# A change to a kernel

A Trainium2 kernel in raw Bass. Each change is traced through the code before it is run; then its result is given, and at the end why.

## The inputs

From the reference program:

~~~python
D_MODEL = 1024
BATCH = 1
SEQ = 512
DEPTH = 2
N_A = max(1, DEPTH // 2)
N_B = DEPTH - N_A
HGRN_HEADS = 8
HGRN_DK = D_MODEL // HGRN_HEADS
HGRN_DV = D_MODEL // HGRN_HEADS
HGRN_FDIM = HGRN_HEADS * HGRN_DK
HGRN_CHUNK = 16
SB_HEADS = 8
SB_HEAD_DIM = 128
SB_DIM = SB_HEADS * SB_HEAD_DIM
SB_QBLOCK = 128
PEER_HEADS = 4
PEER_NKEYS = 128
PEER_N = PEER_NKEYS * PEER_NKEYS
PEER_DK = 256
PEER_TOPK = 16
PEER_TOKEN_BLOCK = 128
NORM_EPS = 1e-6
DEPTH_2 = 1
H_A = 4
DK_A = 128
DV_A = 128
W_A = H_A * DV_A
CONV_W = 4
CHUNK = 64
H_B = 4
R_KV = 128
DV_B = 128
W_B = H_B * DV_B
H_IDX = 8
D_IDX = 64
TOPK_MAX = 256
Q_BLOCK = 128
N_BUCKETS = 32
MAX_EXACT = 16
MAX_DIST = 128
EPS = 1e-6
SPLITS = (3 * W_A, W_A, H_A, H_A, H_B * R_KV, R_KV, W_B, H_IDX * D_IDX, D_IDX, H_IDX)
SPLIT_OFFSETS = (3072 // 2, 2048, 2052, 2056, 2568, 2696, 3208, 3720, 3784)
D_IN = 3792
_drawn_inputs = setup_inputs
def setup_inputs(seed=0):
    out = dict(first_inputs(seed))
    for name, value in second_inputs(seed + 1).items():
        if name != "x":
            out[name + "_2"] = value
    return out
def setup_inputs(seed=0):
    import zlib
    import numpy as np
    out = dict(_drawn_inputs(seed))
    spreads = {}
    factors = {'norm_mix_g': 5.547,
     'norm_ffn_g': 11.333,
     'hgrn_lb_logits': 3.596,
     'hgrn_onorm_g': 7.281,
     'kv_ada_b': 5.399,
     'kv_norm_g': 7.911,
     'final_norm_g': 2.695,
     'b_ada_2': 4.402,
     'g_gdn_2': 27.914,
     'g_kv_2': 8.0,
     'rel_bias_2': 2.828,
     'g_post_2': 10.834}
    for name, (base, spread) in spreads.items():
        noise = np.random.default_rng([zlib.crc32(name.encode()), seed]).standard_normal(out[name].shape)
        drawn = base * np.exp(spread * noise) if base else spread * noise
        out[name] = __import__('jax').numpy.asarray(drawn.astype(out[name].dtype))
    for name, factor in factors.items():
        out[name] = (out[name] * factor).astype(out[name].dtype)
    return out
~~~

## The kernel

This version passes the check below. Parts that the changes do not touch are left out, as marked.

~~~python
from contextlib import ExitStack
import concourse.bass as bass
from concourse import mybir
P = 128
T = 512
NT = T // P
D = 1024
ND = D // P
H = 8
CH = 16
NCH = P // CH
EPS = 1e-6
PH = 4
TOPK = 16
NKEYS = 128
NEXP = NKEYS * NKEYS
SLOTS = PH * TOPK
HA = 4
HB = 4
HI = 8
NSEL = 128
NB = 32
ZR = T + P
LEVELS = 7
NEG = -1.0e30
LOW = -3.0e38
WCOLS = 512
NRING = 3
# ... lines 29 to 35 stand in the diff
U32 = mybir.dt.uint32
ALU = mybir.AluOpType
ACT = mybir.ActivationFunctionType
AX = mybir.AxisListType
VEC = {}
_at = 0
for _name, _n in (("c", 8), ("c_2", 8), ("bias", 136), ("mix_g", 16), ("ffn_g", 16), ("kv_g", 8), ("lb", 16),
                  ("onorm_g", 8), ("pre_g", 8), ("conv", 48), ("gdn_g", 1), ("post_g", 8)):
    VEC[_name] = (_at, _n)
    _at += _n
NVEC = _at
MOD0, MOD1, MODK, MOD2, NMOD = 0, 48, 96, 112, 136
C_ID, C_ONE, C_GE, C_LE, C_LEV = 0, 1, 2, 3, 4
NCONST = C_LEV + LEVELS
class Chain:
    def __init__(self, eng, sem):
        self.eng, self.sem, self.n = eng, sem, 0
    def __call__(self, ins, but=0):
        self.n += 1
        ins.then_inc(self.sem, 1)
        if self.n > but:
            self.eng.wait_ge(self.sem, self.n - but)
# ... lines 58 to 73 left out
def build(nc, io, out, ctx):
    uses = {}
    def sbuf(stack, name, shape, dt=F32):
        uses[name] = uses.get(name, 0) + 1
        if uses[name] > 1:
            name = f"{name}_{uses[name]}"
        return stack.enter_context(nc.sbuf_tensor(name, shape, dt))
    spent = []
    def sems(stack, *names):
        some = [nc.alloc_semaphore(name=n) for n in names]
        stack.callback(spent.extend, some)
        return some
# ... lines 86 to 89 left out
    ps = ctx.enter_context(nc.psum_tensor("ps", [P, 8, 512], F32))
# ... lines 91 to 96 left out
    xT = sbuf(ctx, "xT", [P, ND, T])
    rows = sbuf(ctx, "rows", [P, 5, D])
    ring = sbuf(ctx, "ring", [P, NRING, ND, WCOLS])
    ident, ones = const[:, C_ID, :], const[:, C_ONE, :]
# ... lines 101 to 110 left out
    w_loaded = sems(ctx, *[f"w_loaded{i}" for i in range(NRING)])
    w_parts = []
    for i, s in enumerate(slabs):
        w_parts.append(16 * len(s[2]) + (w_parts[i - NRING] if i >= NRING else 0))
    def load_slab(eng, i):
# ... lines 116 to 118 left out
        src = io[name] if layer is None else io[name][layer]
        src = src.rearrange("(k p) n -> p k n", p=P)
        to = 0
        for a, n in parts:
            eng.dma_start(ring[:, i % NRING, :, to:to + n], src[:, :, a:a + n]).then_inc(w_loaded[i % NRING], 16)
            to += n
    def slab(i):
        return ring[:, i % NRING]
    vslabs = vector_plan()
    v_loaded = sems(ctx, *[f"v_loaded{i}" for i in range(NVRING)])
    def load_vslab(eng, i):
        if i < len(vslabs):
            name, layer, c = vslabs[i]
            src = io[name] if layer is None else io[name][layer]
            eng.dma_start(vring[:, i % NVRING], src.rearrange("(k p) n -> p k n", p=P)[:, :, c:c + VCOLS]).then_inc(
                v_loaded[i % NVRING], 16)
    NBANK = 6
    def project(name, slab_jobs, vectors=(), after=None, beside=None):
        jobs = [(i, job) for i, js in slab_jobs for job in js]
        order = {e: [n for n in range(len(jobs)) if jobs[n][1][1] == e] for e in ("act", "dve")}
# ... lines 139 to 142 left out
        with ExitStack() as st:
            filled, vector_done, part_sum, act_out, dve_out, dve_step, act_step = sems(
                st, *[name + x for x in ("_filled", "_vector", "_part_sum", "_act_out", "_dve_out", "_dve_step", "_act_step")])
            psums = sbuf(st, name + "_psums", [P, NPART, VCOLS]) if nv else None
            taken = {"act": act_out, "dve": dve_out}
            with nc.Block(no_gpsimd_drain=True) as block:
                @block.sync
                def _(sp):
                    for i, _ in slab_jobs:
                        n = last_job[i]
                        sp.wait_ge(filled, n + 1)
                        sp.wait_ge(taken[jobs[n][1][1]], order[jobs[n][1][1]].index(n) + 1)
                        load_slab(sp, i + NRING)
                    if nv and not jobs:
                        sp.wait_ge(part_sum, ND * (nv - 1))
# ... lines 158 to 160 left out
                def _(pool):
                    for m in range(nv):
                        pool.wait_ge(part_sum, ND * (m + 1))
                        load_vslab(pool, v0 + m + NVRING)
                @block.tensor
                def _(pe):
                    def vector_sums(a, b):
                        for m in range(a, b):
                            pe.wait_ge(part_sum, ND * (m + 1))
# ... lines 170 to 175 left out
                    for n, (i, (mms, eng, evac)) in enumerate(jobs):
                        if i != seen:
                            pe.wait_ge(w_loaded[i % NRING], w_parts[i])
                            seen = i
                        bank = ps[:, n % NBANK, :]
                        if n >= NBANK:
                            m = n - NBANK
                            e = jobs[m][1][1]
                            pe.wait_ge(taken[e], order[e].index(m) + 1)
# ... lines 185 to 203 left out
                def _(dve):
                    step = Chain(dve, dve_step)
                    def vector_parts(a, b):
                        for m in range(a, b):
# ... lines 208 to 212 left out
                            acc = psums[:, m % NPART, :]
                            for k in range(ND):
                                one, part = cond[:, k:k + 1], vring[:, i % NVRING, k, :]
# ... lines 216 to 249 left out
    def copy_out(dst):
        def evac(eng, bank, step):
            src = bank[:, :dst.free_size()] if len(dst.shape) == 2 else bank.rearrange("p (a b) -> p a b", b=dst.shape[2])
# ... lines 253 to 256 left out
    def func_out(dst, func, scale=1.0):
# ... lines 258 to 260 left out
    def norm_to_xT(name, mods, work=None):
        with ExitStack() as st:
# ... lines 263 to 269 left out
            with nc.Block(no_gpsimd_drain=True) as block:
                @block.scalar
                def _(act):
# ... lines 273 to 278 left out
                    for k in range(0, ND, 2):
                        act.wait_ge(turned, k + 1)
                        for i, (to, _, _, shift) in enumerate(mods):
                            nc.scalar.activation(to[:, k, :], ps[:, k, :], ACT.Identity, bias=shift[:, k:k + 1],
                                                 scale=norm_a[:, i, k:k + 1]).then_inc(act_out, 1)
# ... lines 284 to 311 left out
        def make(t, c0, tmp):
            def evac(eng, bank, step):
                step(eng.tensor_tensor(tmp[:, :], bank[:, :WCOLS], rows[:, row, c0:c0 + WCOLS], ALU.mult))
                return eng.tensor_tensor(h[:, t, c0:c0 + WCOLS], h[:, t, c0:c0 + WCOLS], tmp[:, :], ALU.add)
            return evac
        return make
    def project_back(name, key, row):
        with ExitStack() as st:
            tmp = sbuf(st, name + "_tmp", [P, WCOLS])
            make = add_gated(row)
            first = first_of[key]
# ... lines 323 to 328 left out
        nc.scalar.activation(x, x, ACT.Exp, scale=-0.5).then_inc(root_out, 1)
# ... lines 330 to 349 left out
    def make_rows():
        with ExitStack() as st:
            gp = sbuf(st, "gp", [P, ND])
            spread = sbuf(st, "spread", [P, 2, ND, P])
            diag_ready, summed, row_out, gp_ready = sems(st, "diag_ready", "summed", "row_out", "gp_ready")
# ... lines 355 to 382 left out
    def hgrn(q_all, f_all, v_all, g_all):
# ... lines 384 to 390 left out
        with stk:
# ... lines 392 to 397 left out
            NR = len(reach)
            qg, state, scores, kend = (tl[n] for n in names[12:])
# ... lines 400 to 414 left out
            with nc.Block(no_gpsimd_drain=True) as block:
                @block.scalar
                def _(act):
                    act.wait_ge(gates_ready, 1)
                    for t, k in schedule:
# ... lines 420 to 424 left out
                        elif k == EXPS:
# ... lines 426 to 429 left out
                            nc.scalar.activation(ke[p], ke[p], ACT.Exp).then_inc(exp_ready, 1)
                        elif k == TURN and t < NT - 1:
# ... lines 432 to 434 left out
                            nc.scalar.activation(kend, bank2(2), ACT.Copy).then_inc(kend_out, 1)
                        elif k == OUT:
                            act.wait_ge(o_done, t + 1)
                            nc.scalar.activation(o[t], bank2(4), ACT.Copy).then_inc(o_out, 1)
# ... lines 439 to 442 left out
                def _(pe):
                    for t, k in schedule:
                        p = t % 2
                        if REACH <= k < REACH + NCH:
# ... lines 447 to 450 left out
                            for a in range(H):
                                keys = CH * (c + 1)
# ... lines 453 to 455 left out
                            mm.then_inc(scored, 1)
# ... lines 457 to 464 left out
                        elif k == OUT:
# ... lines 466 to 470 left out
                            for a in range(H):
                                dst = ps[:, 4 + a // 4, P * (a % 4):P * (a % 4) + P]
# ... lines 473 to 484 left out
                def _(dve):
# ... lines 486 to 496 left out
                    for t, k in schedule:
                        p = t % 2
                        el = els[:, p]
                        if k == CUM:
# ... lines 501 to 505 left out
                            last = chunks(cum)[:, :, :, CH - 1:CH]
# ... lines 507 to 517 left out
                        elif REACH <= k <= REACH + NCH:
                            c = k - REACH
                            dst, src = reach[c % NR], reach[(c - 1) % NR]
# ... lines 521 to 524 left out
                            if c >= NR:
                                dve.wait_ge(scored, NCH * t + c - NR + 1)
# ... lines 527 to 535 left out
                        elif k == TURN:
                            dve.wait_ge(scored, NCH * (t + 1))
                            if t:
                                dve.wait_ge(o_done, t)
                            vec_e.copy_predicated(scores, upto.unsqueeze(1).broadcast_to([P, H, P]), bank2(0)).then_inc(masked, 1)
# ... lines 541 to 548 left out
                            else:
                                dve.sem_inc(qg_ready, 1)
# ... lines 551 to 569 left out
    def peer(l, row):
        with ExitStack() as st:
            xk = sbuf(st, "xk", [P, NT, D])
            norm_to_xT(f"p{l}", [(xT, v("ffn_g", 8 * l, 8), mod[:, 48 * l + 32:48 * l + 40], mod[:, 48 * l + 24:48 * l + 32])], work=xk)
            qr = sbuf(st, "qr", [P, 2 * PH, T])
            f = first_of[f"peer_q{l}"]
            keys = sbuf(st, "keys", [P, 2 * PH, NKEYS])
            sc = rows[:, 0, :].rearrange("p (g n) -> p g n", g=2 * PH)
            hot = sbuf(st, "hot", [P, SLOTS, TOPK])
            cand = hot[:].rearrange("p (h k) i -> p h (k i)", h=PH)
            iota16 = sbuf(st, "iota16", [P, TOPK])
            top = sbuf(st, "top", [P, 2 * PH, TOPK])
            topi = sbuf(st, "topi", [P, 2 * PH, TOPK], U32)
            topf = sbuf(st, "topf", [P, 2 * PH, TOPK])
            best = sbuf(st, "best", [P, PH, TOPK])
            flat = sbuf(st, "flat", [P, PH, TOPK], U32)
            part_i = sbuf(st, "part_i", [P, SLOTS], U32)
            part_f = sbuf(st, "part_f", [P, SLOTS])
# ... lines 588 to 610 stand in the diff
                def take():
                    if t == 0:
# ... lines 613 to 619 stand in the diff
                    last = len(some) - 1
                    for i, (vals, best_v, best_i) in enumerate(some):
                        step(ve.max(best_v[:, 0:8], vals), but=last)
                    for i, (vals, best_v, best_i) in enumerate(some):
                        step(ve.max_index(best_i[:, 0:8], best_v[:, 0:8], vals), but=last)
                    for i, (vals, best_v, best_i) in enumerate(some):
                        step(ve.match_replace(vals, best_v[:, 0:8], vals, LOW), but=last)
                    for i, (vals, best_v, best_i) in enumerate(some):
                        step(ve.max(best_v[:, 8:16], vals), but=last)
                    for i, (vals, best_v, best_i) in enumerate(some):
                        step(ve.max_index(best_i[:, 8:16], best_v[:, 8:16], vals), but=last - i)
                square = [P, TOPK, TOPK]
                def halves(a):
                    top16([(sc[:, g, :], top[:, g, :], topi[:, g, :]) for g in (2 * a, 2 * a + 1)])
                def pairs(a):
                    step(ve.tensor_copy(topf[:, 2 * a:2 * a + 2, :], topi[:, 2 * a:2 * a + 2, :]), but=1)
                    step(ve.tensor_tensor(cand[:, a, :].rearrange("p (i j) -> p i j", j=TOPK),
                                          top[:, 2 * a, :].unsqueeze(2).broadcast_to(square),
                                          top[:, 2 * a + 1, :].unsqueeze(1).broadcast_to(square), ALU.add))
                    top16([(cand[:, a, :], best[:, a, :], flat[:, a, :])])
                def name(a):
                    own = slice(TOPK * a, TOPK * a + TOPK)
                    for s, dst in ((0, e1), (1, e2)):
                        if s == 0:
                            step(ve.tensor_scalar(part_i[:, own], flat[:, a, :], 4, None, ALU.logical_shift_right))
                        else:
                            step(ve.tensor_scalar(part_i[:, own], flat[:, a, :], TOPK - 1, None, ALU.bitwise_and))
                        step(ve.tensor_copy(part_f[:, own], part_i[:, own]))
                        step(ve.tensor_tensor(hot[:, own, :], part_f[:, own].unsqueeze(2).broadcast_to(square),
                                              iota16[:].unsqueeze(1).broadcast_to(square), ALU.is_equal))
                        step(ve.tensor_tensor(hot[:, own, :], hot[:, own, :], topf[:, 2 * a + s, :].unsqueeze(1).broadcast_to(square),
                                              ALU.mult))
# ... lines 652 to 829 stand in the diff
        total = sum(wide)
        with ExitStack() as st:
            z, e, sp_ = (sbuf(st, "sb_" + x, [P, 2, total]) for x in ("z", "e", "sp"))
            keep = sbuf(st, "sb_keep", [P, total], I32)
            (made, z_out, keep_ready, small, logs, sp_ready, cs_done, z_sum, weights, o_done, o_out, dve_s, act_s) = sems(
                st, *["sb_s_" + x for x in ("made", "z_out", "keep", "small", "logs", "sp", "cs", "sum", "weights",
                                            "o_done", "o_out", "dve", "act")])
            def strip(b, n, m=None):
                m = n if m is None else m
                a = off[n] + P * (m - n)
                bank, at = a // 512, a % 512
                return ps[:, b + bank, at:at + wide[m]]
            def part(x, n, m=None):
# ... lines 843 to 846 left out
            with nc.Block(no_gpsimd_drain=True) as block:
                @block.tensor
                def _(pe):
                    def products(a):
# ... lines 851 to 855 left out
                        mm.then_inc(made, 1)
# ... lines 857 to 882 left out
                def _(act):
                    def finish(a):
                        act.wait_ge(z_sum, a + 1)
                        nc.scalar.activation(e[:, a % 2], e[:, a % 2], ACT.Exp).then_inc(weights, 1)
                    def take(a):
                        act.wait_ge(o_done, a + 1)
                        nc.scalar.activation(xT[:, a, :], ps[:, 6 + a % 2, :], ACT.Copy).then_inc(o_out, 1)
                    for a in range(H):
# ... lines 891 to 895 left out
                        nc.scalar.activation(sp_[:, a % 2], sp_[:, a % 2], ACT.Exp, scale=-1.0).then_inc(small, 1)
# ... lines 897 to 906 left out
                def _(dve):
# ... lines 908 to 913 left out
                    def take(a):
                        dve.wait_ge(made, a + 1)
                        if a >= 2:
                            dve.wait_ge(z_sum, a - 1)
                        nc.vector.copy_predicated(z[:, a % 2], keep[:], three(0)).then_inc(z_out, 1)
# ... lines 919 to 922 left out
                    def total_z(a):
# ... lines 924 to 926 left out
                        nc.vector.tensor_tensor(e[:, a % 2], z[:, a % 2], three(3), ALU.subtract).then_inc(z_sum, 1)
# ... lines 928 to 933 left out
    def second_block():
        with ExitStack() as st:
# ... lines 936 to 938 left out
            loaded, squared, root_in, root_mid, root_out = sems(st, "fn_loaded", "fn_squared", "fn_root_in", "fn_root_mid", "fn_root_out")
            with nc.Block(no_gpsimd_drain=True) as block:
                @block.sync
                def _(sp):
                    sp.dma_start(frow[:], io["rowvec"][0:1, 0:D].broadcast_to([P, D])).then_inc(loaded, 16)
# ... lines 944 to 951 left out
                def _(dve):
                    dve.wait_ge(squared, NT)
                    nc.vector.tensor_scalar(ss[:], ss[:], 1.0 / D, EPS, ALU.mult, ALU.add).then_inc(root_in, 1)
# ... lines 955 to 959 left out
        with ExitStack() as st:
# ... lines 961 to 965 left out
            with ExitStack() as st2:
# ... lines 967 to 976 left out
                brow_stored, bias_loaded = sems(st2, "brow_stored", "bias_loaded")
# ... lines 978 to 985 left out
    def in_second(qkv, z_a, z_b, ba, q_b, iq, ik, ckv, ckvT, iw, score, raw, tap, wik, gain_b, bias, brow, scratch,
# ... lines 987 to 1045 left out
        with ExitStack() as st:
            made, squared, normed, ckv_turned, dve_s, root_in, root_mid, root_out = sems(
# ... lines 1048 to 1097 left out
    def search(st, iq, ik, iw, score, njobs):
        rel = sbuf(st, "rel", [P, 2, T])
        m8 = sbuf(st, "m8", [P, NT, 8])
        pair_made, rel_out, rel_used, best8, dve_s = sems(st, "pair_made", "rel_out", "rel_used", "best8", "search_dve")
        pairs = [(t, a) for t in range(1, NT) for a in range(HI)]
        PER = 3
        FIRST = len(pairs) // PER
# ... lines 1105 to 1259 left out
    def delta(qkv, z_a, ba, gain_b):
        with ExitStack() as st:
# ... lines 1262 to 1334 left out
            MIX = LAST + 1
# ... lines 1336 to 1339 left out
            with nc.Block(no_gpsimd_drain=True) as block:
                @block.tensor
                def _(pe):
# ... lines 1343 to 1350 left out
                    for t, k in schedule:
# ... lines 1352 to 1407 left out
                                mm = nc.tensor.matmul(bank(t, 0)[:, a, :], tl["at"][:, a, :], tl["vn"][:, a, :], start=(t == 0),
                                                      stop=True)
# ... lines 1410 to 1415 left out
                        elif MIX <= k < MIX + 4:
                            part, half = (k - MIX) // 2, (k - MIX) % 2
# ... lines 1418 to 1425 left out
                def _(act):
                    nc.scalar.preload_act_table_set("natural_log_exp_and_others")
                    for t, k in schedule:
# ... lines 1429 to 1464 left out
                        elif k in (MIX + 1, MIX + 3):
                            part = (k - MIX) // 2
# ... lines 1467 to 1480 left out
                def _(dve):
# ... lines 1482 to 1487 left out
                    for t, k in schedule:
# ... lines 1489 to 1522 left out
                            ve.tensor_tensor(tl["at"], bank(t, 0), tl["decay"], ALU.mult)
                            ve.tensor_tensor(tl["qnT"], tl["qnT"], tl["erow"], ALU.mult)
                        elif k == EYE:
                            dve.wait_ge(sg["y"], L * u + 1)
                            ve.tensor_tensor(tl["xn"], eye, bank(t, 1), ALU.subtract).then_inc(sg["x"], 1)
# ... lines 1528 to 1532 left out
                        elif k in LEVEL and LEVEL[k][0] == "z":
# ... lines 1534 to 1538 left out
                            ve.tensor_tensor(tl["xt"], tl["xt"], bank(t, 0), ALU.subtract).then_inc(sg["x"], 1)
# ... lines 1540 to 1560 left out
                        elif k == MSUM:
# ... lines 1562 to 1564 left out
                            ve.tensor_scalar(one, one, 1.0 / D, EPS, ALU.mult, ALU.add).then_inc(sg["root_in"], 1)
                        elif k == FINAL:
                            dve.wait_ge(sg["root_out"], 3 * u + 3)
                            halves = [x.rearrange("p h x -> p (h x)") for x in (tl["lt"], tl["decay"])]
# ... lines 1569 to 1573 left out
                            ve.tensor_tensor(h[:, t, 512:1024], h[:, t, 512:1024], halves[1], ALU.add).then_inc(sg["ready"], 1)
    def first_loads():
        with ExitStack() as st:
            e = sbuf(st, "pre_e", [P, 2, 16])
            m = sbuf(st, "pre_m", [P, H])
            loaded, h_loaded, shifted, powers, dve_s, act_s = sems(
                st, "loaded", "h_loaded", "shifted", "powers", "pre_dve", "pre_act")
            with nc.Block(no_gpsimd_drain=True) as block:
                @block.sync
                def _(sp):
                    sp.dma_start(vec[:], io["vec"]).then_inc(loaded, 16)
                    sp.dma_start(const[:], io["const"]).then_inc(loaded, 16)
                    sp.dma_start(imask[:], io["imask"]).then_inc(loaded, 16)
                    sp.dma_start(h[:], io["x"][0].rearrange("(t p) d -> p t d", p=P)).then_inc(h_loaded, 16)
                    sp.wait_ge(loaded, 48)
                    sp.wait_ge(h_loaded, 16)
# ... lines 1590 to 1594 left out
                def _(act):
                    act.wait_ge(loaded, 48)
                    nc.scalar.activation(e[:, 0, :], v("c", 0, 16), ACT.Exp, scale=-1.0).then_inc(powers, 1)
                    act.wait_ge(shifted, 1)
                    nc.scalar.activation(e[:, 1, :], e[:, 1, :], ACT.Exp).then_inc(powers, 1)
                @block.vector
                def _(dve):
# ... lines 1602 to 1604 left out
                    nc.vector.tensor_tensor(
                        e[:, 1, :].rearrange("p (a b) -> p a b", b=H), v("lb").rearrange("p (a b) -> p a b", b=H),
                        m[:].unsqueeze(1).broadcast_to([P, 2, H]), ALU.subtract).then_inc(shifted, 1)
# ... lines 1608 to 1616 left out
    with ExitStack() as st:
# ... lines 1618 to 1621 left out
        with ExitStack() as st_v:
# ... lines 1623 to 1628 left out
            first = 2 * D // VCOLS
# ... lines 1630 to 1632 left out
            for part, i in enumerate(range(first_of["hgrn_in"], first_of["hgrn_out"])):
                if part < 4:
                    dst, func = (q_all, ACT.Silu) if part < 2 else (f_all, ACT.Sigmoid)
# ... lines 1636 to 1662 left out
                                        for t in range(NT)]) for g in range(2)]
                        + [(fq + g, [(by_column(P * j, xq), "act",
                                      func_out(qs_all[:, 4 * g + j, :], ACT.Copy, float(P) ** -0.5))
                                     for j in range(4)]) for g in range(2)])
            stick_breaking(k_all, vs_all, qs_all)
    project_back("sb_out", "sb_out", 2)
    peer(1, 3)
    recycle()
    second_block()
def kernel(**inputs):
    import numpy as np
    import concourse.bacc as bacc
    from concourse.bass_utils import run_bass_kernel_spmd
    a = {k: np.ascontiguousarray(x) for k, x in inputs.items()}
# ... lines 1677 to 1683 stand in the diff
             "lb": cols(a["hgrn_lb_logits"], 16), "onorm_g": cols(a["hgrn_onorm_g"], 8), "pre_g": cols(a["g_pre_2"], 8),
             "conv": cols(a["conv_w_2"], 48), "gdn_g": cols(a["g_gdn_2"], 1), "post_g": cols(a["g_post_2"], 8)}
# ... lines 1686 to 1691 stand in the diff
    nc = bacc.Bacc("TRN2", target_bir_lowering=False, num_devices=1)
    io = {k: nc.dram_tensor("in_" + k, x.shape, mybir.dt.from_np(x.dtype), kind="ExternalInput").ap()
          for k, x in arrays.items()}
    out = nc.dram_tensor("out", (1, T, D), F32, kind="ExternalOutput").ap()
    program(nc, io, out)
    r = run_bass_kernel_spmd(nc, [{"in_" + k: x for k, x in arrays.items()}], core_ids=[0])
    return r.results[0]["out"]
def shape_constants(np):
    p, f = np.arange(P)[:, None], np.arange(P)[None, :]
    const = [p == f, np.ones((P, P)), p >= f, p <= f]
    for k in range(LEVELS):
        b = 1 << k
        const.append((p // (2 * b) == f // (2 * b)) & (p // b % 2 == 0) & (f // b % 2 == 1))
    dist = np.maximum(T - 1 - np.arange(ZR), 0)
# ... lines 1706 to 1711 left out
~~~

## The check

Each version is built for the chip and then run in the instruction-level simulator with its race detector on. The run must end, and the outputs must be finite and agree with the reference within bounds. A version can fail by a data race, a semaphore race, a deadlock, NaN or inf, wrong values, a read of memory that it has not written, or a refusal by the build. The simulator fills memory that was never written with NaN and refuses most reads of bytes that still belong to an earlier tile.

## Change 1, to the kernel above

~~~diff
--- before.py
+++ after.py
@@ -29,7 +29,7 @@
 VCOLS = 256
 NVRING = 3
 NPART = 8
-GRING = 12
+GRING = 6
 NDIAG = 3
 F32 = mybir.dt.float32
 I32 = mybir.dt.int32
@@ -588,23 +588,36 @@
             e1 = sbuf(st, "e1", [P, SLOTS])
             e2 = sbuf(st, "e2", [P, SLOTS])
             psum4 = sbuf(st, "psum4", [P, PH])
-            idx = sbuf(st, "idx", [P, NT, SLOTS], U32)
-            gate = sbuf(st, "gate", [P, NT, SLOTS])
-            hid = sbuf(st, "hid", [P, SLOTS])
-            w = sbuf(st, "w", [P, SLOTS])
+            idx = sbuf(st, "idx", [P, 2, SLOTS], U32)
+            gate = sbuf(st, "gate", [P, 2, SLOTS])
+            hid = sbuf(st, "hid", [P, 2, SLOTS])
+            gelu_of = sbuf(st, "gelu", [P, NDIAG])
+            weight_of = sbuf(st, "w", [P, NDIAG])
             acc = sbuf(st, "acc", [P, D])
-            got = sbuf(st, "got", [P, GRING, D])
+            got = sbuf(st, "got", [P, GRING, 2, D])
             diag = sbuf(st, "diag", [P, NDIAG, P])
             landed = sems(st, *[f"landed{l}_{i}" for i in range(GRING)])
-            (keys_loaded, back, back_out, q_filled, q_out, scored, taken, routed, used_dve, used_pe, hid_ready, act_done, w_ready, diag_ready,
-             sum_out, best_ready, exps, dve_s, iota_ready) = sems(st, *[f"peer{l}_" + x for x in (
-                "keys", "back", "back_out", "q_filled", "q_out", "scored", "taken", "routed", "used_dve", "used_pe", "hid", "gelu", "w", "diag",
-                "sum_out", "best", "exps", "dve", "iota")])
-            tables = [io["peer_u"].rearrange("l n d -> (l n) d"), io["peer_v"].rearrange("l n d -> (l n) d")]
-            order = [(t, b, k) for t in range(NT) for b in range(2) for k in range(SLOTS)]
-            by_pe = [b == 1 and k % 3 != 0 for t, b, k in order]
-            pe_reads = [sum(by_pe[:n + 1]) for n in range(len(order))]
-            dve_reads = [n + 1 - pe_reads[n] for n in range(len(order))]
+            (keys_loaded, made, made_out, scored, taken, routed, dotted, gelu_done, w_done, diag_ready, used_pe, sum_out, best_ready,
+             exps, shared, dve_s, iota_ready) = sems(st, *[f"peer{l}_" + x for x in (
+                "keys", "made", "made_out", "scored", "taken", "routed", "dotted", "gelu", "w", "diag", "used_pe", "sum_out", "best",
+                "exps", "shared", "dve", "iota")])
+            table = io["peer_uv"].rearrange("l n d -> (l n) d")
+            order = [(t, k) for t in range(NT) for k in range(SLOTS)]
+            made_after = {}
+            for m in range(2 * PH):
+                made_after[3 * m + 2] = 4 + m
+            for m in range(2 * (NT - 1)):
+                made_after[3 * m + 3] = 4 + 2 * PH + m
+            queries_by = 4 + 2 * PH
+            rows_by = [2] + [queries_by + 2 * (t - 1) for t in range(1, NT)]
+            made_at = {}
+            for k in sorted(made_after):
+                made_at[made_after[k]] = len(made_at) + 4
+            SCORE_1 = 3 * (2 * PH - 1) + 5
+            def groups(t):
+                return [(a, a + 1) for a in range(PH)] if t == 0 else [(0, PH)]
+            def shared_by(t, a):
+                return a + 1 if t == 0 else PH + t
             def route(t, step):
                 ve = nc.vector
                 pieces = []
@@ -613,7 +626,7 @@
                         step.eng.wait_ge(iota_ready, 1)
                     step.eng.wait_ge(scored, t + 1)
                     ve.tensor_copy(sc.rearrange("p g n -> p (g n)"),
-                                   ps[:, 2 * (t % 2):2 * (t % 2) + 2, :].rearrange("p a b -> p (a b)")).then_inc(taken, 1)
+                                   ps[:, 0:2, :].rearrange("p a b -> p (a b)")).then_inc(taken, 1)
                     step.eng.wait_ge(taken, t + 1)
                 pieces.append(take)
                 def top16(some):
@@ -652,178 +665,178 @@
                         step(ve.tensor_reduce(dst[:, own], hot[:, own, :], AX.X, ALU.add))
                     step(ve.tensor_scalar(e1[:, own], e1[:, own], float(NKEYS), float(l * NEXP), ALU.mult, ALU.add))
                     step(ve.tensor_tensor(e1[:, own], e1[:, own], e2[:, own], ALU.add))
-                    ve.tensor_copy(idx[:, t, own], e1[:, own]).then_inc(routed, 1)
-                for a in range(PH):
-                    pieces += [lambda a=a: halves(a), lambda a=a: pairs(a), lambda a=a: name(a)]
-                def shift():
-                    step(ve.tensor_tensor(gate[:, t, :].rearrange("p (h k) -> p h k", h=PH), best[:],
-                                          best[:, :, 0:1].broadcast_to([P, PH, TOPK]), ALU.subtract))
-                    step.eng.sem_inc(best_ready, 1)
-                pieces.append(shift)
-                def softmax():
-                    step.eng.wait_ge(exps, t + 1)
-                    g4 = gate[:, t, :].rearrange("p (h k) -> p h k", h=PH)
-                    step(ve.tensor_reduce(psum4[:], g4, AX.X, ALU.add))
-                    step(ve.reciprocal(psum4[:], psum4[:]))
-                    step(ve.tensor_tensor(g4, g4, psum4[:].unsqueeze(2).broadcast_to([P, PH, TOPK]), ALU.mult))
-                pieces.append(softmax)
+                    ve.tensor_copy(idx[:, t % 2, own], e1[:, own]).then_inc(routed, 1)
+                def heads_of(a, b):
+                    return gate[:, t % 2, TOPK * a:TOPK * b].rearrange("p (h k) -> p h k", k=TOPK)
+                def shift(a, b):
+                    ve.tensor_tensor(heads_of(a, b), best[:, a:b, :], best[:, a:b, 0:1].broadcast_to([P, b - a, TOPK]),
+                                     ALU.subtract).then_inc(best_ready, 1)
+                def softmax(a, b):
+                    step.eng.wait_ge(exps, shared_by(t, a))
+                    step(ve.tensor_reduce(psum4[:, a:b], heads_of(a, b), AX.X, ALU.add))
+                    step(ve.reciprocal(psum4[:, a:b], psum4[:, a:b]))
+                    ve.tensor_tensor(heads_of(a, b), heads_of(a, b), psum4[:, a:b].unsqueeze(2).broadcast_to([P, b - a, TOPK]),
+                                     ALU.mult).then_inc(shared, 1)
+                if t == 0:
+                    for a in range(PH):
+                        pieces += [lambda a=a: halves(a), lambda a=a: pairs(a), lambda a=a: name(a), lambda a=a: shift(a, a + 1),
+                                   lambda a=a: softmax(a, a + 1)]
+                else:
+                    for a in range(PH):
+                        pieces += [lambda a=a: halves(a), lambda a=a: pairs(a), lambda a=a: name(a)]
+                    pieces += [lambda: shift(0, PH), lambda: softmax(0, PH)]
                 return pieces
+            FIRST = 6
+            LATER = 1 + 3 * PH + 2
+            piece_slots = {0: [k for k in range(1, SLOTS, 2)], 1: [4 * i + 1 for i in range(LATER)]}
+            def exps_after(t):
+                slots = {}
+                if t == 0:
+                    for a in range(1, PH):
+                        slots[piece_slots[0][5 * (a - 1) + 3]] = (0, a)
+                    at = piece_slots[0][5 * (PH - 1) + LATER - 2]
+                else:
+                    at = piece_slots[1][LATER - 2]
+                if t < NT - 1:
+                    slots[at] = (t + 1, 0)
+                return slots
             with nc.Block() as block:
                 @block.sync
                 def _(sp):
                     sp.dma_start(keys[:], io["keysT"][l].rearrange("g k n -> k g n")).then_inc(keys_loaded, 16)
                     for g in range(2):
-                        sp.wait_ge(q_filled, 2 + PH * (g + 1))
+                        sp.wait_ge(made, made_at[4 + PH * (g + 1) - 1] + 1)
                         load_slab(sp, f + g + NRING)
                     sp.wait_ge(keys_loaded, 16)
                 @block.tensor
                 def _(pe):
                     def scores(t):
-                        if t >= 2:
-                            pe.wait_ge(taken, t - 1)
+                        if t:
+                            pe.wait_ge(taken, t)
                         for g in range(2 * PH):
-                            mm = nc.tensor.matmul(ps[:, 2 * (t % 2) + g // 4, P * (g % 4):P * (g % 4) + P],
+                            mm = nc.tensor.matmul(ps[:, g // 4, P * (g % 4):P * (g % 4) + P],
                                                   qr[:, g, P * t:P * t + P], keys[:, g, :], start=True, stop=True)
                         mm.then_inc(scored, 1)
-                    for g in range(2):
-                        pe.wait_ge(w_loaded[(f + g) % NRING], w_parts[f + g])
-                        for j in range(PH):
+                    def make(m, j):
+                        if j >= 2:
+                            pe.wait_ge(made_out, j - 1)
+                        bank = 6 + j % 2
+                        if m < 2:
+                            pe.wait_ge(w_loaded[(f + m) % NRING], w_parts[f + m])
+                            for i in range(PH):
+                                for k in range(ND):
+                                    mm = nc.tensor.matmul(ps[:, bank, P * i:P * i + P], slab(f + m)[:, k, P * i:P * i + P],
+                                                          xT[:, k, 0:P], start=(k == 0), stop=(k == ND - 1))
+                        elif 4 <= m < queries_by:
+                            g = m - 4
                             for k in range(ND):
-                                mm = nc.tensor.matmul(ps[:, 6 + g, P * j:P * j + P], slab(f + g)[:, k, P * j:P * j + P],
-                                                      xT[:, k, 0:P], start=(k == 0), stop=(k == ND - 1))
-                        mm.then_inc(q_filled, 1)
+                                mm = nc.tensor.matmul(ps[:, bank, 0:T - P], slab(f + g // PH)[:, k, P * (g % PH):P * (g % PH) + P],
+                                                      xT[:, k, P:T], start=(k == 0), stop=(k == ND - 1))
+                        else:
+                            n = m - 2 if m < 4 else m - queries_by + 2
+                            for i in range(4):
+                                mm = nc.tensor.transpose(ps[:, bank, P * i:P * i + P],
+                                                         xT[:, 4 * (n % 2) + i, P * (n // 2):P * (n // 2) + P], ident)
+                        mm.then_inc(made, 1)
+                    make(0, 0)
+                    make(1, 1)
                     pe.wait_ge(keys_loaded, 16)
-                    pe.wait_ge(q_out, 2)
+                    pe.wait_ge(made_out, 2)
                     scores(0)
-                    for n in range(2 * NT):
-                        if n >= 2:
-                            pe.wait_ge(back_out, n - 1)
-                        for j in range(4):
-                            mm = nc.tensor.transpose(ps[:, 4 + n % 2, P * j:P * j + P],
-                                                     xT[:, 4 * (n % 2) + j, P * (n // 2):P * (n // 2) + P], ident)
-                        mm.then_inc(back, 1)
-                    for g in range(2 * PH):
-                        pe.wait_ge(q_out, 1 + g)
-                        for k in range(ND):
-                            mm = nc.tensor.matmul(ps[:, 6 + g % 2, 0:T - P], slab(f + g // PH)[:, k, P * (g % PH):P * (g % PH) + P],
-                                                  xT[:, k, P:T], start=(k == 0), stop=(k == ND - 1))
-                        mm.then_inc(q_filled, 1)
-                    pe.wait_ge(q_out, 2 + 2 * PH)
-                    scores(1)
-                    for n, (t, b, k) in enumerate(order):
-                        if not by_pe[n]:
-                            continue
-                        m = pe_reads[n] - 1
-                        first, last = k == 1, k in (SLOTS - 2, SLOTS - 1) and not any(by_pe[n + 1:n + 2])
-                        if first and t:
-                            pe.wait_ge(sum_out, t)
-                        elif first:
-                            pe.wait_ge(back_out, 2 * NT)
-                        pe.wait_ge(diag_ready, m + 1)
-                        pe.wait_ge(landed[n % GRING], 16 * (n // GRING + 1))
+                    make(2, 2)
+                    make(3, 3)
+                    for n, (t, k) in enumerate(order):
+                        if k == 0 and t >= 2:
+                            pe.wait_ge(sum_out, t - 1)
+                        pe.wait_ge(diag_ready, n + 1)
                         for g in range(2):
-                            mm = nc.tensor.matmul(ps[:, 4 + g, :], diag[:, m % NDIAG, :], got[:, n % GRING, 512 * g:512 * g + 512],
-                                                  start=first, stop=last)
+                            mm = nc.tensor.matmul(ps[:, 2 + 2 * (t % 2) + g, :], diag[:, n % NDIAG, :], got[:, n % GRING, 1, 512 * g:512 * g + 512],
+                                                  start=(k == 0), stop=(k == SLOTS - 1))
                         mm.then_inc(used_pe, 1)
-                        if last and t + 2 < NT:
-                            scores(t + 2)
+                        if t == 0 and k in made_after:
+                            make(made_after[k], made_at[made_after[k]])
+                        if t == 0 and k == SCORE_1:
+                            pe.wait_ge(made_out, made_at[queries_by - 1] + 1)
+                            scores(1)
+                        if 0 < t < NT - 1 and k == 0:
+                            scores(t + 1)
                 @block.gpsimd
                 def _(pool):
                     nc.gpsimd.iota(iota16[:], [[1, TOPK]], base=0, channel_multiplier=0,
                                    allow_small_or_imprecise_dtypes=True).then_inc(iota_ready, 1)
-                    for n, (t, b, k) in enumerate(order):
-                        if b == 0 and k % TOPK == 0:
+                    for n, (t, k) in enumerate(order):
+                        if k % TOPK == 0:
                             pool.wait_ge(routed, PH * t + k // TOPK + 1)
                         if n >= GRING:
-                            m = n - GRING
-                            pool.wait_ge(used_pe if by_pe[m] else used_dve, pe_reads[m] if by_pe[m] else dve_reads[m])
+                            pool.wait_ge(used_pe, n - GRING + 1)
                         nc.gpsimd.indirect_dma_start(
-                            out=got[:, n % GRING, :], out_offset=None, in_=tables[b],
-                            in_offset=bass.IndirectOffsetOnAxis(ap=idx[:, t, k:k + 1], axis=0),
+                            out=got[:, n % GRING].rearrange("p a d -> p (a d)"), out_offset=None, in_=table,
+                            in_offset=bass.IndirectOffsetOnAxis(ap=idx[:, t % 2, k:k + 1], axis=0),
                         ).then_inc(landed[n % GRING], 16)
                 @block.scalar
                 def _(act):
-                    def exp_gates(t):
-                        act.wait_ge(best_ready, t + 1)
-                        nc.scalar.activation(gate[:, t, :], gate[:, t, :], ACT.Exp).then_inc(exps, 1)
-                    def queries(m):
-                        act.wait_ge(q_filled, m + 1)
+                    def exp_gates(t, a):
+                        a0, a1 = groups(t)[a]
+                        act.wait_ge(best_ready, shared_by(t, a))
+                        part = gate[:, t % 2, TOPK * a0:TOPK * a1]
+                        nc.scalar.activation(part, part, ACT.Exp).then_inc(exps, 1)
+                    def take(m, j):
+                        act.wait_ge(made, j + 1)
+                        bank = 6 + j % 2
                         if m < 2:
-                            dst, src = qr[:, PH * m:PH * m + PH, 0:P], ps[:, 6 + m, :].rearrange("p (j x) -> p j x", j=PH)
+                            dst, src = qr[:, PH * m:PH * m + PH, 0:P], ps[:, bank, :].rearrange("p (j x) -> p j x", j=PH)
+                        elif 4 <= m < queries_by:
+                            dst, src = qr[:, m - 4, P:T], ps[:, bank, 0:T - P]
                         else:
-                            dst, src = qr[:, m - 2, P:T], ps[:, 6 + m % 2, 0:T - P]
-                        nc.scalar.activation(dst, src, ACT.Copy).then_inc(q_out, 1)
-                    for m in range(2):
-                        queries(m)
-                    for n in range(2 * NT):
-                        act.wait_ge(back, n + 1)
-                        nc.scalar.activation(xk[:, n // 2, 512 * (n % 2):512 * (n % 2) + 512], ps[:, 4 + n % 2, :],
-                                             ACT.Copy).then_inc(back_out, 1)
-                    for m in range(2, 2 + 2 * PH):
-                        queries(m)
-                    exp_gates(0)
-                    m = 0
-                    for t in range(NT):
-                        act.wait_ge(hid_ready, t + 1)
-                        nc.scalar.activation(hid[:], hid[:], ACT.Gelu).then_inc(act_done, 1)
-                        act.wait_ge(w_ready, t + 1)
-                        for k in range(SLOTS):
-                            if k % 3 == 0:
-                                continue
-                            if m >= NDIAG:
-                                act.wait_ge(used_pe, m - NDIAG + 1)
-                            nc.scalar.activation(diag[:, m % NDIAG, :], ident, ACT.Copy, scale=w[:, k:k + 1]).then_inc(diag_ready, 1)
-                            m += 1
-                        if t < NT - 1:
-                            exp_gates(t + 1)
+                            n = m - 2 if m < 4 else m - queries_by + 2
+                            dst, src = xk[:, n // 2, 512 * (n % 2):512 * (n % 2) + 512], ps[:, bank, :]
+                        nc.scalar.activation(dst, src, ACT.Copy).then_inc(made_out, 1)
+                    for m in range(4):
+                        take(m, m)
+                    exp_gates(0, 0)
+                    for n, (t, k) in enumerate(order):
+                        i = n % NDIAG
+                        if k % TOPK == 0 and (t == 0 or k == 0):
+                            act.wait_ge(shared, shared_by(t, k // TOPK))
+                        act.wait_ge(dotted, n + 1)
+                        nc.scalar.activation(gelu_of[:, i:i + 1], hid[:, t % 2, k:k + 1], ACT.Gelu).then_inc(gelu_done, 1)
+                        act.wait_ge(gelu_done, n + 1)
+                        nc.scalar.activation(weight_of[:, i:i + 1], gelu_of[:, i:i + 1], ACT.Copy, scale=gate[:, t % 2, k:k + 1]).then_inc(w_done, 1)
+                        if n >= NDIAG:
+                            act.wait_ge(used_pe, n - NDIAG + 1)
+                        act.wait_ge(w_done, n + 1)
+                        nc.scalar.activation(diag[:, i, :], ident, ACT.Copy, scale=weight_of[:, i:i + 1]).then_inc(diag_ready, 1)
+                        if t == 0 and k in made_after:
+                            take(made_after[k], made_at[made_after[k]])
+                        if k in exps_after(t):
+                            exp_gates(*exps_after(t)[k])
                 @block.vector
                 def _(dve):
                     step = Chain(dve, dve_s)
+                    def finish(t):
+                        bank = 2 + 2 * (t % 2)
+                        dve.wait_ge(used_pe, SLOTS * (t + 1))
+                        nc.vector.tensor_tensor(acc[:], ps[:, bank:bank + 2, :].rearrange("p a b -> p (a b)"), rows[:, row, :],
+                                                ALU.mult).then_inc(sum_out, 1)
+                        dve.wait_ge(sum_out, t + 1)
+                        step(nc.vector.tensor_tensor(h[:, t, :], h[:, t, :], acc[:], ALU.add))
                     pieces = route(0, step)
-                    share_first = pieces.pop()
-                    for piece in pieces[:4]:
+                    for piece in pieces[:FIRST]:
                         piece()
-                    pieces = pieces[4:]
-                    dve.wait_ge(back_out, 2 * NT)
-                    for n, (t, b, k) in enumerate(order):
-                        if (b, k) == (0, 0):
+                    pieces = pieces[FIRST:]
+                    for n, (t, k) in enumerate(order):
+                        if k == 0:
                             pieces += route(t + 1, step) if t < NT - 1 else []
-                        if (b, k) == (1, 0):
-                            if t == 0:
-                                share_first()
-                            dve.wait_ge(act_done, t + 1)
-                            nc.vector.tensor_tensor(w[:], hid[:], gate[:, t, :], ALU.mult).then_inc(w_ready, 1)
-                            dve.wait_ge(w_ready, t + 1)
-                        row_in = got[:, n % GRING, :]
-                        if not by_pe[n]:
-                            dve.wait_ge(landed[n % GRING], 16 * (n // GRING + 1))
-                        if b == 0:
-                            nc.vector.tensor_tensor_reduce(row_in, row_in, xk[:, t, :], 1.0, 0.0, ALU.mult, ALU.add,
-                                                           hid[:, k:k + 1]).then_inc(used_dve, 1)
-                            if k == SLOTS - 1:
-                                dve.wait_ge(used_dve, dve_reads[n])
-                                dve.sem_inc(hid_ready, 1)
-                        elif k == 0:
-                            nc.vector.tensor_scalar(acc[:], row_in, w[:, 0:1], None, ALU.mult).then_inc(used_dve, 1)
-                        elif not by_pe[n]:
-                            dve.wait_ge(used_dve, dve_reads[n] - 1)
-                            nc.vector.scalar_tensor_tensor(acc[:], row_in, w[:, k:k + 1], acc[:], ALU.mult,
-                                                           ALU.add).then_inc(used_dve, 1)
-                        early = t == 0 and k < 3 * (3 * PH)
-                        if (k % (3 if early else TOPK) == 1 if b == 0 else k % 3 == 1) and len(pieces) > 1:
+                            dve.wait_ge(made_out, made_at[rows_by[t] + 1] + 1 if t else rows_by[t] + 2)
+                        row_in = got[:, n % GRING, 0, :]
+                        dve.wait_ge(landed[n % GRING], 16 * (n // GRING + 1))
+                        nc.vector.tensor_tensor_reduce(row_in, row_in, xk[:, t, :], 1.0, 0.0, ALU.mult, ALU.add,
+                                                       hid[:, t % 2, k:k + 1]).then_inc(dotted, 1)
+                        if pieces and k in piece_slots[min(t, 1)]:
                             pieces.pop(0)()
-                        if (b, k) == (1, SLOTS - 1):
-                            while len(pieces) > 1:
-                                pieces.pop(0)()
-                            dve.wait_ge(used_dve, dve_reads[n])
-                            dve.wait_ge(used_pe, pe_reads[n])
-                            nc.vector.tensor_tensor(acc[:], acc[:], ps[:, 4:6, :].rearrange("p a b -> p (a b)"), ALU.add).then_inc(sum_out, 1)
-                            dve.wait_ge(sum_out, t + 1)
-                            step(nc.vector.tensor_tensor(acc[:], acc[:], rows[:, row, :], ALU.mult))
-                            step(nc.vector.tensor_tensor(h[:, t, :], h[:, t, :], acc[:], ALU.add))
-                            for piece in pieces:
-                                piece()
-                            pieces = []
+                        if t and k == 3:
+                            finish(t - 1)
+                    finish(NT - 1)
     def stick_breaking(k_all, vs_all, q_in):
         off = [0, 512, 1024, 896]
         wide = [T - P * n for n in range(NT)]
@@ -1677,7 +1690,7 @@
     def cols(x, n):
         return np.ascontiguousarray(x.reshape(n, P).T)
     arrays = {k: a[k] for k in ("x", "ada_w", "hgrn_w_in", "hgrn_w_out", "kv_ada_w", "kv_w", "sb_w_q", "sb_w_out",
-                                "peer_w_q", "peer_u", "peer_v", "w_ada_2", "w_in_2", "w_uv_2", "w_out_2")}
+                                "peer_w_q", "w_ada_2", "w_in_2", "w_uv_2", "w_out_2")}
     parts = {"c": cols(a["c"], 8), "c_2": cols(a["c_2"], 8),
              "bias": np.concatenate([cols(a["ada_b"], 96), cols(a["kv_ada_b"], 16), cols(a["b_ada_2"], 24)], 1),
              "mix_g": cols(a["norm_mix_g"], 16), "ffn_g": cols(a["norm_ffn_g"], 16), "kv_g": cols(a["kv_norm_g"], 8),
@@ -1686,6 +1699,7 @@
     arrays["vec"] = np.concatenate([parts[k] for k in VEC], 1)
     arrays["rowvec"] = np.concatenate([a["final_norm_g"].reshape(1, -1), a["g_kv_2"].reshape(1, -1),
                                        a["a_log_2"].reshape(1, -1), a["dt_bias_2"].reshape(1, -1)], 1)
+    arrays["peer_uv"] = np.concatenate([a["peer_u"], a["peer_v"]], 2)
     arrays["keysT"] = np.ascontiguousarray(a["peer_subkeys"].reshape(2, 2 * PH, NKEYS, P).transpose(0, 1, 3, 2))
     arrays.update(shape_constants(np))
     arrays["rel_bias"] = a["rel_bias_2"]
~~~

### Trace

1. Hunks, in order.
- GRING goes from 12 to 6.
- Buffers: `idx`, `gate` and `hid` become two tiles deep; `w` is replaced by `gelu_of` and `weight_of` [P, 3]; `got` becomes [P, 6, 2, D]. Semaphores are renamed, and `table`, `made_after` and `made_at` are new.
- `take` in `route` always reads banks 0:2. `name` writes `idx[:, t % 2]`. `shift` and `softmax` work per head at t = 0.
- All engine bodies of `peer` are rewritten: banks 0-1 scores, 2-3 and 4-5 sums, 6-7 `make`.
- Host side: `peer_u` and `peer_v` become `peer_uv`.

2. Space and names. Old `got` is 12·1024·4 = 49152 bytes; the new one is 6·2·1024·4 = 49152. `idx` and `gate` drop 512 bytes each, `hid` grows by 256, `w` loses 256, and two 12-byte tiles arrive. The total shrinks. The semaphore tuple has 17 targets and 17 names. `peer_uv` concatenates on axis 2, so a row is u then v, 2048 wide. `got[:, n % GRING].rearrange("p a d -> p (a d)")` is 2048 wide: half 0 is u, half 1 is v. The index still adds `l*NEXP`, matching "(l n) d". The gather stays on GpSimd.

3. The `made` numbering. `made_after`: k = 2,5,…,23 give items 4..11; k = 3,6,…,18 give items 12..17. Sorted by k, `made_at` is 4→4, 12→5, 5→6, 13→7, 6→8, 14→9, 7→10, 15→11, 8→12, 16→13, 9→14, 17→15, 10→16, 11→17. The tensor engine calls `make` and ScalarE calls `take` at the same k, so j agrees.

4. Are banks 6 and 7 overwritten before being taken? `make` at j ≥ 2 has `pe.wait_ge(made_out, j - 1)`, meaning takes 0..j-2 are done, and j-2 was the last user of that bank. At j = 4 (k = 2) it waits for 3; at j = 17 (k = 23) for 16. ScalarE did those at smaller k. This closes.

5. Slabs and `xk`. Sync waits for `made` 11 (item 7, j = 10) and 18 (item 11, j = 17), the last readers of slabs f and f+1. DVE waits `made_out` 4 at t = 0, then `made_at[13]+1` = 8, `made_at[15]+1` = 12 and `made_at[17]+1` = 16. Items 12,13 give n = 2,3, which is tile 1; items 16,17 give tile 3. Every `xk` read follows its copy.

6. Scores. `scores(0)` waits `made_out` 2, and `qr[:, :, 0:P]` comes from items 0 and 1. After k = 26, `scores(1)` waits `made_at[11]+1` = 18, so all of `qr` is written, and then `taken` 1. `scores(2)` at t = 1, k = 0 waits `taken` 2; `scores(3)` waits `taken` 3. Does this cycle with `take`? At t = 0 there are 21 − 6 = 15 leftover pieces, so `take` of route 1 is piece 15, at k = 31. It waits `scored` 2, issued after matmul 26, which needs only dot 26. At t = 1 `take` is at k = 1, after `scores(2)` behind matmul 64. No cycle.

7. Exponentials against pieces. The t = 0 slots are 1,3,…,63, and 30 pieces end at k = 59. Shift of head a = 1,2,3 is piece 3, 8, 13: k = 7, 17, 27. `exps_after(0)` gives `piece_slots[0][5*(a-1)+3]`, the same. Shift of tile 1 is piece 28, k = 57; `at` is index 15+13 = 28, also k = 57. The softmaxes at 9, 19, 29 and 59 wait `exps` 2..5.
Can DVE at k = 9 hold ScalarE short of its exp after k = 7? ScalarE needs `dotted` 8, `used_pe` 5 and `best_ready` 2; all are available. For t ≥ 1, shift is piece 13, k = 53, and `piece_slots[1][13]` = 53.

8. `shared`: four increments at t = 0, one per later tile. ScalarE waits a+1 at k = 16a, then PH+t at k = 0. Head 3's softmax is at k = 29, before 48. `name` pieces for heads 1, 2, 3 run at k = 5, 15, 25, ahead of the gathers at 16, 32, 48 plus the 6-deep lookahead. Tile 1's first name is at k = 37.

9. The gather ring. Pool waits `used_pe` n−5 before rewriting slot n % 6; DVE waits `landed` 16·(n//6+1). The tensor engine reads `got[..., 1, ...]` with no wait on `landed`. Is the v half ordered after the gather? It waits `diag_ready` n+1; the diag waits `w_done` n+1, the weight waits `gelu_done` n+1, the gelu waits `dotted` n+1, and that dot was issued after `landed`. One DMA carries both halves, so the chain covers the read. The same chain puts DVE's in-place write of half 0 before `used_pe` n+1, so Pool's rewrite is safe. The Trainium skill says only the full 16 means all the DMA's data landed; each slot has its own semaphore and one gather in flight.

10. The small ScalarE ring, i = n % 3. `gelu_of[i]` at n follows the weight of n−3, whose `w_done` was waited. `diag[i]` waits `used_pe` n−2, so matmul n−3 is done. `weight_of[i]` at n is written before that wait: can the diag copy of n−3 still be reading it? Only `used_pe` n−3 has been waited, which covers n−4. Between them, on the same ScalarE queue, the gelu and weight of n−2 and n−1 were issued and waited to completion. The Trainium skill states that ScalarE is strict FIFO, and those later completed instructions lie behind the diag copy. The write comes after the read.

11. Two-deep buffers. `finish(t-1)` at (t, k = 3) waits `used_pe` 64·t, so all ScalarE and tensor work of tile t−1 is over. `idx[(t+1)%2]` is rewritten at k = 13 or later and `gate[(t+1)%2]` at k = 53. Gathers of t−1 were seen landed by DVE. `hid[t%2]` is first rewritten at (t, k = 0); its readers belong to t−2, closed by `finish(t-2)` in tile t−1.

12. Sum banks. Tile t uses 2+2(t%2) and the next. At t ≥ 2, k = 0 the tensor engine waits `sum_out` t−1, made by `finish(t-2)` at (t−1, k = 3). Does DVE's wait at (t, 3) deadlock? It needs matmul 64t−1, which needs dots already issued and `shared` values already given. No. `start=(k == 0)` comes once per bank per tile; interleaved `make` and `scores` target banks 6-7 and 0-1, so no other group clears these `has_written` bits. At (t, 3) DVE reads one pair while the tensor engine writes the other.

13. The removed steps on `shift`, and on the last multiply of `softmax`: the shift's consumer waits `exps`, whose producer waits `best_ready`; the multiply's consumer waits `shared`. `best` was finished by a chain wait in `top16`; a head's row is rewritten only by the next tile's `pairs`, several waited steps later. `psum4` is waited after both the reduce and the reciprocal.

14. Operands. The gelu and weight are [P, 1] SBUF operands, the weight with a [P, 1] pointer scale, as `ident` scaled by `weight_of` is. GpSimd touches no PSUM. The arithmetic is gelu(u·x) times gate, times v, summed in fp32, then times `rows[:, row, :]` into h: the same function as before. Tile 3 has `finish(2)` at k = 3, and `finish(3)` comes after the loop, behind the last trip, n = 255.

15. Weighing. No fault was met. The riskiest new access is the tensor engine's read of the v half with no direct wait on `landed`; `pe.wait_ge(diag_ready, n + 1)` closes it through `dotted`. Second is the reuse of `weight_of`, closed by ScalarE's own order and the waited instructions between. The forecast is a pass.

Verdict before the run: it passes the check (chance of passing: 85 in 100).

### Result

The version passed the check. It also gave the right result on a Trainium2 chip.

## Why change 1 passed

A near version deadlocked:

~~~text
DeadlockException: Deadlock detected!
simulate(): machine quiescent with 32 timeline(s) still parked — deadlock:
  Core 0: PE waits for ACT, ACT waits for DVE, DVE waits for PE.
  Core 0: PE is stuck at I-3742 (Matmult, kernel.py:753): peer0_diag (Sem192) is 32 and must be >= 33. ACT I-5756 (Activation, kernel.py:808) would add 1, but comes 3 instructions after I-5751, 
~~~

From that version to this one:

~~~diff
--- before.py
+++ after.py
@@ -606,7 +606,7 @@
             made_after = {}
             for m in range(2 * PH):
-                made_after[4 * m + 2] = 4 + m
+                made_after[3 * m + 2] = 4 + m
             for m in range(2 * (NT - 1)):
-                made_after[4 * m + 4] = 4 + 2 * PH + m
+                made_after[3 * m + 3] = 4 + 2 * PH + m
             queries_by = 4 + 2 * PH
             rows_by = [2] + [queries_by + 2 * (t - 1) for t in range(1, NT)]
@@ -614,5 +614,5 @@
             for k in sorted(made_after):
                 made_at[made_after[k]] = len(made_at) + 4
-            SCORE_1 = 4 * (2 * PH - 1) + 6
+            SCORE_1 = 3 * (2 * PH - 1) + 5
             def groups(t):
                 return [(a, a + 1) for a in range(PH)] if t == 0 else [(0, PH)]
~~~

The easiest break is the DVE piece that takes tile 1's scores. Tile 0 has 21 pieces and `FIRST = 6`, so 15 remain for k = 1, 3, …, 29. `take` of `route(1, step)` is therefore issued at k = 31, after dot 31, and waits for `scored` 2. The in-order DVE issues no dot 32 until then. So `scores(1)` must come on PE no later than after matmul 31.

Here `SCORE_1 = 3 * (2 * PH - 1) + 5` is 26. The queries it needs end at k = 3·7 + 2 = 23, so `made_out` 18 can be reached.

In the near version `SCORE_1` was 4·7 + 6 = 34, with the last query item at k = 30. Matmuls 32 to 34 then needed dots 32 to 34, behind DVE's wait. That matches the message: `peer0_diag` is 32, from dots 0 to 31, and PE needs 33. ACT waits for DVE's dot 32, and DVE (likely in `take`) waits for PE's `scored` 2. Both hunks matter: with 26 alone, `made_out` 18 would still need the item at k = 30 (not run).

The rule, from the code: each queue runs in order, so a wait must not precede, on its own queue, work that its producer needs.

The trace in hindsight. The forecast was right. Step 6 decided it: 21 − 6 = 15 puts `take` at k = 31, and `scores(1)` follows matmul 26, so the cycle cannot form; the near version, with 34, shows this is the limit that matters. Step 15 ranks the v half of `got` as the riskiest access rather than this cycle, though step 6 had closed the cycle. Step 10 rests on ScalarE's strict FIFO from the Trainium skill together with waits on later instructions. No step rested on left-out lines. The run settles the doubts on deadlock and on values, and a chip run also gave the right result.

To carry over. When work is interleaved into a per-item pipeline at fixed trip numbers, compute the trip at which each consumer queue blocks and the trip after which its producer issues. Where the producer's later trips need the blocked queue, its trip must not come after the consumer's (here 26 against 31).
